# A change to a kernel

A Trainium2 kernel in raw Bass. Each change is traced through the code before it is run; then its result is given, and at the end why.

## The inputs

From the reference program:

~~~python
D_MODEL = 1024
BATCH = 1
SEQ = 512
DEPTH = 2
DEC_BATCH = 8
DEC_SEQ = 1
PAST_LEN = 2048
PAGE_SIZE = 128
PLE_DIM = 256
N_MIXERS = 2
N_A = (DEPTH + 1) // 2
N_B = DEPTH // 2
EPS = 1e-6
ML_HEADS = 4
ML_DV = D_MODEL // ML_HEADS
ML_DK = ML_DV // 2
ML_CHUNK = 64
ML_HK = ML_HEADS * ML_DK
ML_IN = 2 * ML_HK + 2 * D_MODEL + 2 * ML_HEADS
FORGET_BIAS = 3.0
SW_HEADS = 16
SW_KV_HEADS = 4
SW_HD = D_MODEL // SW_HEADS
SW_GROUP = SW_HEADS // SW_KV_HEADS
WINDOW = 128
SW_BLOCK = WINDOW
SW_IN = (SW_HEADS + 2 * SW_KV_HEADS) * SW_HD
ROPE_THETA = 10000.0
D_FF = 2816
CONV_W = 3
kernel_name = "hybrid_mlstm_swa_convffn_decode_step"
_drawn_inputs = setup_inputs
def setup_inputs(seed: int = 0) -> dict:
    key = jax.random.key(seed)
    ks = iter(jax.random.split(key, 32))
    def nrm(shape, scale=1.0):
        return jax.random.normal(next(ks), shape, jnp.float32) * scale
    nbuf = min(WINDOW, PAST_LEN)
    D = D_MODEL
    return {
        "x_prompt": nrm((BATCH, SEQ, D)),
        "x_sample": nrm((DEC_BATCH, DEC_SEQ, D)),
        "p_prompt": nrm((DEPTH, BATCH, SEQ, PLE_DIM)),
        "p_sample": nrm((DEPTH, DEC_BATCH, DEC_SEQ, PLE_DIM)),
        "state_mlstm_C": nrm((N_A, DEC_BATCH, ML_HEADS, ML_DK, ML_DV)),
        "state_mlstm_n": nrm((N_A, DEC_BATCH, ML_HEADS, ML_DK)),
        "state_mlstm_m": nrm((N_A, DEC_BATCH, ML_HEADS)),
        "cache_swa_k": nrm((N_B, DEC_BATCH, nbuf, SW_KV_HEADS, SW_HD)),
        "cache_swa_v": nrm((N_B, DEC_BATCH, nbuf, SW_KV_HEADS, SW_HD)),
        "state_conv": nrm((DEPTH, DEC_BATCH, CONV_W - 1, 2 * D_FF)),
        "g_pre_mix": 1.0 + nrm((DEPTH, D), 0.02),
        "g_post_mix": 1.0 + nrm((DEPTH, D), 0.02),
        "g_pre_ffn": 1.0 + nrm((DEPTH, D), 0.02),
        "g_post_ffn": 1.0 + nrm((DEPTH, D), 0.02),
        "g_ple": 1.0 + nrm((DEPTH, D), 0.02),
        "ml_w_in": nrm((N_A, D, ML_IN), D ** -0.5),
        "ml_b_gate": nrm((N_A, 2 * ML_HEADS), 0.1) + jnp.repeat(jnp.array([0.0, FORGET_BIAS], jnp.float32), ML_HEADS),
        "ml_w_out": nrm((N_A, D, D), D ** -0.5),
        "sw_w_in": nrm((N_B, D, SW_IN), D ** -0.5),
        "sw_sinks": nrm((N_B, SW_HEADS), 0.5),
        "sw_w_out": nrm((N_B, SW_HEADS * SW_HD, D), (SW_HEADS * SW_HD) ** -0.5),
        "ffn_w_up": nrm((DEPTH, D, 2 * D_FF), D ** -0.5),
        "ffn_conv_w": nrm((DEPTH, CONV_W, 2 * D_FF), CONV_W ** -0.5),
        "ffn_conv_b": nrm((DEPTH, 2 * D_FF), 0.02),
        "ffn_w_down": nrm((DEPTH, D_FF, D), D_FF ** -0.5),
        "ple_w_proj": nrm((DEPTH, PLE_DIM, D), PLE_DIM ** -0.5),
        "ple_w_gate": nrm((DEPTH, D, D), D ** -0.5),
    }
def setup_inputs(seed=0):
    import zlib
    import numpy as np
    out = dict(_drawn_inputs(seed))
    spreads = {}
    factors = {'g_post_ffn': 3.377, 'g_ple': 200.0, 'sw_sinks': 8.0}
    for name, (base, spread) in spreads.items():
        noise = np.random.default_rng([zlib.crc32(name.encode()), seed]).standard_normal(out[name].shape)
        drawn = base * np.exp(spread * noise) if base else spread * noise
        out[name] = __import__('jax').numpy.asarray(drawn.astype(out[name].dtype))
    for name, factor in factors.items():
        out[name] = (out[name] * factor).astype(out[name].dtype)
    return out
~~~

## The kernel

This version passes the check below. Parts that the changes do not touch are left out, as marked.

~~~python
from contextlib import ExitStack
import concourse.bass as bass
from concourse import mybir
F32 = mybir.dt.float32
F32R = mybir.dt.float32r
BF16 = mybir.dt.bfloat16
ALU = mybir.AluOpType
ACT = mybir.ActivationFunctionType
AXX = mybir.AxisListType.X
P = 128
D = 1024
KT = D // P
SEQ, DEC = 512, 8
T = SEQ + DEC
HT = T // 2
NL = 2
# ... lines 17 to 19 left out
NB = SEQ // P
# ... lines 21 to 35 left out
NGAIN = NL * 5 * KT
SPLIT = 3
# ... lines 38 to 56 left out
for _s in ORDER:
    CHUNK0[_s] = _c
    for _k in range(COUNT[_s]):
# ... lines 60 to 63 left out
        elif _s[:2] == "up" and SPLIT <= _k < 2 * SPLIT:
            _slot = NRING + _k - SPLIT
# ... lines 66 to 72 left out
        _c += 1
READ0, YREAD0, ACC0, SUM, MA0 = {}, {}, {}, {}, {}
_r = _y = _a = _n = _m = 0
# ... lines 76 to 84 stand in the diff
        _m += SPLIT
    if _s == "qkv":
        _a += 1 + KT
# ... lines 88 to 91 left out
        "ple1": 9 * KT + 4 * NB + 1}
SQ0 = {"kv": 0, "up0": KT, "ple0": 3 * KT, "up1": 5 * KT, "ple1": 7 * KT}
ADD0 = {"mout": 0, "down0": 2 * KT, "sout": 4 * KT, "down1": 6 * KT}
# ... lines 95 to 102 stand in the diff
C_SEL = 5 * P
C_THREE = C_SEL + NH * P
C_EYE = C_THREE + DEC
# ... lines 106 to 117 left out
def build(nc, g):
    with ExitStack() as ctx:
# ... lines 120 to 154 left out
        cg = sb("cg", [P, T])
        cv = sb("cv", [P, T])
        rotated = at("rotated", [P, 2, T], sb.top)
        sq = sb("sq", [P, 2, T])
        acc = sb("acc", [P, T])
        rstd = sb("rstd", [P, T])
# ... lines 161 to 164 left out
        gains = front[:, 0:NGAIN].rearrange("p (l n k) -> p l n k", l=NL, n=5)
# ... lines 166 to 172 left out
        ones = const[:, C_ONES:C_ONES + P]
# ... lines 174 to 186 left out
        y_down = at("y_down", [P, KT, T], xL_at)
# ... lines 188 to 286 left out
        sums = psum("sums", [P, 2, 512])
# ... lines 288 to 301 left out
        s_mm, s_read = sem("chunk_done"), sem("tile_read")
        s_eps, s_h = sem("eps_set"), sem("embedding_added")
        s_xh, s_xr, s_sq, s_squ = sem("x_high"), sem("x_ready"), sem("squared"), sem("squares_summed")
        s_acc, s_ss, s_root, s_rootp = sem("acc_done"), sem("sum_ready"), sem("root_ready"), sem("pre_root_ready")
        s_yr, s_dve, s_act = sem("y_read"), sem("dve_step"), sem("act_step")
        s_ma, s_pw, s_pwr = sem("first_half_done"), sem("p_product"), sem("p_product_read")
# ... lines 308 to 312 left out
        s_c1, s_update, s_added = sem("conv_second"), sem("update_ready"), sem("update_added")
# ... lines 314 to 350 left out
        def tokens(q):
            return slice(q * HT, (q + 1) * HT)
# ... lines 353 to 358 left out
        def halves(ap):
            return ap.rearrange("p (q t) -> p q t", q=2)
# ... lines 361 to 460 left out
        def update(k):
            return cv[:, k % 2 * HT:(k % 2 + 1) * HT]
        def band_and_sinks(pool):
# ... lines 464 to 483 left out
            for dst, src in ((kc[:, :, :, 0:WINDOW], g.kc_in), (vc[:], g.vc_in)):
                pool.dma_start(dst, src).then_inc(s_cache, 16)
# ... lines 486 to 517 left out
        def _(pool):
# ... lines 519 to 595 left out
            for layer in range(NL):
                up, down, ple = f"up{layer}", f"down{layer}", f"ple{layer}"
# ... lines 598 to 615 left out
                if layer == 0:
                    pool.wait_ge(s_mm, CHUNK0["ple0"] + 1 + NEXTRA)
                    nc.gpsimd.memset(qpad[:], 0.0).then_inc(s_qz, 1)
                    for dst, src in ((sinks[:], g.sinks), (cos_t[:], g.cos_t), (sin_t[:], g.sin_t)):
                        pool.dma_start(dst, src).then_inc(s_swc, 16)
# ... lines 621 to 628 left out
                    pool.wait_ge(s_ss, SUM["qkv", 0])
                    nc.gpsimd.memset(acc[:], 0.0).then_inc(s_acc, 1)
# ... lines 631 to 636 left out
        def _(act):
            chain = Chain(act, s_act)
            def high(stage, k):
# ... lines 640 to 642 left out
                nc.scalar.activation(wH[j][:, 0:n], raw[j][:, 0:n], ACT.Copy).then_inc(s_high, 1)
# ... lines 644 to 646 left out
            def root(stage, q, dst):
                act.wait_ge(s_ss, SUM[stage, q])
                nc.scalar.activation(dst[:, tokens(q)], sums[:, q, 0:HT], ACT.Sqrt, bias=eps[:, 0:1],
                                     scale=1.0 / D).then_inc(s_root, 1)
            def pre_root(stage, q):
                act.wait_ge(s_squ, KT + PREROOT[stage, q])
                nc.scalar.activation(rstd[:, tokens(q)], sums[:, q, 0:HT], ACT.Sqrt, bias=eps[:, 0:1],
                                     scale=1.0 / (32 * D if (stage, q) in GROUPED else D)).then_inc(s_rootp, 1)
            def group_sums(stage, q):
                act.wait_ge(s_psum, GROUPED[stage, q])
                nc.scalar.activation(square(stage, q, 0), sums[:, q, 0:HT], ACT.Copy).then_inc(s_psumr, 1)
            def inputs(stage, k, q, layer, norm):
                act.wait_ge(s_added, ADD0[POST[stage]] + KT * q + k + 1)
# ... lines 660 to 666 stand in the diff
                    else:
                        act.wait_ge(s_mm, CHUNK0[stage] + COUNT[stage])
                    src, k, acc0 = bank(stage, c)[:, q, 0:HT], c, ACC0[stage] + 1
                else:
                    if q == 0:
                        act.wait_ge(s_ma, MA0[stage] + c + 1)
# ... lines 673 to 679 stand in the diff
            def first_high(c, half):
                act.wait_ge(s_raw[c] if half else s_raw0[c], 16)
                part = slice(half * HALF, (half + 1) * HALF)
                nc.scalar.activation(wH[c][:, part], raw[c][:, part], ACT.Copy).then_inc(s_high if half else s_high0, 1)
# ... lines 684 to 688 left out
            for k in range(KT):
# ... lines 690 to 701 left out
                nc.scalar.activation(xH[:, k, :], h[:, k, :], ACT.Copy,
                                     scale=gains[:, 0, G_PRE_MIX, k:k + 1]).then_inc(s_xh, 1)
# ... lines 704 to 707 left out
            nc.scalar.activation(gpart[:], sums[:, 0, 0:HT], ACT.Copy).then_inc(s_gpart, 1)
            high("kv", 3)
            act.wait_ge(s_squ, KT)
            nc.scalar.activation(halves(rstd[:]), sums[:, :, 0:HT], ACT.Sqrt, bias=eps[:, 0:1],
                                 scale=1.0 / D).then_inc(s_root, 1)
            for c in range(COUNT["kv"]):
# ... lines 714 to 720 left out
                if c == 4:
                    act.wait_ge(s_rows, 1)
                    nc.scalar.activation(srow[:], srow[:], ACT.Exp).then_inc(s_rexp, 1)
                    nc.scalar.activation(erow, brow[:], ACT.Exp, scale=-1.0).then_inc(s_rexp, 1)
# ... lines 725 to 735 left out
            def decays(n):
# ... lines 737 to 743 left out
                for j in range(NB):
                    block = slice(j * P, j * P + P)
                    last = nc.scalar.activation(prob[:, n % 2, block], cg[:, block], ACT.Exp, bias=acol[:, j, n:n + 1])
                last.then_inc(s_expd, 1)
            def numerators(n):
                for b in range(NB):
                    if b % 2 == 0:
                        act.wait_ge(s_den, 2 * n + b // 2 + 1)
                    nc.scalar.activation(ytok[n % 2][:, b, :], num_bank(b)[:, 0:DV], ACT.Copy,
                                         scale=rden[:, NB * (n % 2) + b:NB * (n % 2) + b + 1]).then_inc(s_nr, 1)
# ... lines 754 to 756 left out
            def x_high(n):
                act.wait_ge(s_afin, n + 2)
                for k in (2 * n, 2 * n + 1):
                    nc.scalar.activation(xH[:, k, :], o_tile(k), ACT.Copy).then_inc(s_xh, 1)
# ... lines 761 to 780 left out
            def feed_forward(layer, mixer, y, beside):
                up, down, pw, ple = f"up{layer}", f"down{layer}", f"pw{layer}", f"ple{layer}"
                if layer:
                    act.wait_ge(s_out, 16 * STORED_L0)
                for c in range(KT):
                    if c + NRING < KT:
# ... lines 787 to 821 stand in the diff
                def hid_high(p):
                    act.wait_ge(s_gated, FT * layer + p + 1)
                    nc.scalar.activation(touch[:], eps[:], ACT.Copy)
                    nc.scalar.activation(hidH[:, p, :], cv[:], ACT.Copy).then_inc(s_hh, 1)
                for c in range(UP):
                    if c > SPLIT:
                        high(*ahead(up, c + 2))
                    r, dst = c % 2, (cg, cv)[c % 2]
                    if r:
                        act.wait_ge(s_cc, UP * layer + c)
                        nc.scalar.activation(cg[:], cg[:], ACT.Silu).then_inc(s_silu, 1)
# ... lines 833 to 837 left out
                    nc.scalar.activation(dst[:], u[:, r, 2:], ACT.Identity, bias=taps[:, r, 3:4],
                                         scale=taps[:, r, 2:3]).then_inc(s_ca, 1)
                hid_high(FT - 1)
                for c in range(COUNT[down] - 2):
                    high(down, c + 2)
                    if c == 4:
                        act.wait_ge(s_p, 16 * (layer + 1))
                        nc.scalar.activation(pH[:], pin[:], ACT.Copy).then_inc(s_ph, 1)
                    if c % 2:
# ... lines 847 to 853 stand in the diff
                high(pw, 0)
                load_sqrt()
                def p_copy(j):
                    for q in range(2):
                        if j % 4 == 3 and q == 1:
                            act.wait_ge(s_mm, CHUNK0[pw] + j // 4 + 1)
                        else:
                            act.wait_ge(s_pw, 2 * (KT - 1) * layer + 2 * j + q + 1 - j // 4)
# ... lines 862 to 877 stand in the diff
                ple_input(6, 0)
                p_copy(3)
                ple_input(7, 0)
# ... lines 881 to 883 left out
                high(ple, 1)
                ple_input(0, 1)
                p_copy(6)
# ... lines 887 to 897 stand in the diff
                pre_root(ple, 1)
                for c in range(5, KT):
                    high(ple, c)
# ... lines 901 to 903 left out
                def last_sigmoid():
                    for i, piece in enumerate(PIECES):
                        act.wait_ge(s_read, READ0[ple] + KT + i)
                        nc.scalar.activation(sg[3][:, piece], sg[3][:, piece], ACT.Sigmoid).then_inc(s_sig, 1)
                def next_high(c):
                    if layer + 1 < NL:
                        act.wait_ge(s_h, KT * layer + c + 1)
                        nc.scalar.activation(pxH[:, c, :], h[:, c, :], ACT.Copy,
                                             scale=gains[:, layer + 1, G_PRE_MIX, c:c + 1]).then_inc(s_xh, 1)
                        if c >= 2:
                            act.wait_ge(s_acc, ACC0["qkv"] + c)
                        nc.scalar.activation(sq[:, c % 2, :], h[:, c, :], ACT.Square).then_inc(s_psq, 1)
# ... lines 916 to 956 left out
            def turn_read(gi):
# ... lines 958 to 961 left out
                if both_on_act(gi):
                    step = nc.scalar.activation(softT_of(gi)[:, :, n], side[:, :, n], ACT.Copy)
                else:
                    step = nc.scalar.activation(softT_of(gi)[:, 0, n], side[:, 0, n], ACT.Copy)
                step.then_inc(s_tua, 1)
            def att_high(gi):
                act.wait_ge(s_pv, gi + 1)
                nc.scalar.activation(att_part(xH, gi), weighed(gi), ACT.Copy).then_inc(s_xh, 1)
# ... lines 970 to 975 left out
            def x_high_samples(c):
                if c == 5:
                    act.wait_ge(s_satt, 1)
                    nc.scalar.activation(xH[:, :, SEQ:T], att[:, :, SEQ:T], ACT.Copy).then_inc(s_xh, 1)
            for c in range(COUNT["qkv"]):
# ... lines 981 to 990 left out
                if c == 0:
                    act.wait_ge(s_ss, SUM["qkv", 0])
                    nc.scalar.activation(halves(rstd[:]), sums[:, :, 0:HT], ACT.Sqrt, bias=eps[:, 0:1],
                                         scale=1.0 / D).then_inc(s_root, 1)
# ... lines 995 to 1008 left out
        def _(pe):
# ... lines 1010 to 1018 left out
            def half_product(c, w, x, k, q, out, first, last):
                wh, wl = (t[SLOT[c]][:, w * P:w * P + P] for t in (wH, wL))
                nc.tensor.matmul(out, wh, x[0][:, k, tokens(q)], start=first, stop=False)
                nc.tensor.matmul(out, wh, x[1][:, k, tokens(q)], start=False, stop=False)
                return nc.tensor.matmul(out, wl, x[0][:, k, tokens(q)], start=False, stop=last)
            def weights_ready(c):
                pe.wait_ge(s_low, c + 1)
            def chunk(stage, k0, x, fresh=False, between=lambda k: None):
# ... lines 1027 to 1029 left out
                for k in range(KT):
# ... lines 1031 to 1033 left out
                    if k < KT - 1:
                        between(k)
                mm.then_inc(s_mm, 1)
            def free_after(stage, k0):
                r = READ0[stage]
                if stage == "kv":
                    if k0 == SPLIT:
                        pe.wait_ge(s_gread, 1)
                    else:
                        pe.wait_ge(s_read, r + (k0 - 3 if k0 < SPLIT + 3 else k0 - 1))
                elif stage[:2] == "up" or stage[:3] == "ple":
                    pe.wait_ge(s_read, r + (k0 - 2 if k0 < SPLIT + 2 else k0 - 1))
                elif r + k0 >= 2:
                    pe.wait_ge(s_read, r + k0 - 1)
            def square_group(stage, q, part):
                pe.wait_ge(s_sq, SQ0[stage] + KT * q + 4 * part + 4)
                if part == 0:
                    pe.wait_ge(s_root, ROOT[POST[stage], q])
                for j in range(4):
                    mm = nc.tensor.matmul(sums[32 * j:32 * j + 32, q, 0:HT], ones[:, 0:32], square(stage, q, 4 * part + j),
                                          start=(part == 0), stop=(part == 1), skip_group_check=True)
                if part:
                    mm.then_inc(s_psum, 1)
            def square_sum(stage, q):
                if (stage, q) in GROUPED:
                    pe.wait_ge(s_psumr, GROUPED[stage, q])
                else:
                    pe.wait_ge(s_root, ROOT[POST[stage], q])
# ... lines 1062 to 1081 stand in the diff
                    j = 2 * (k % 2) + q
                    mm = nc.tensor.matmul(sums[32 * j:32 * j + 32, 0, 0:HT], wg[:, k, :], h[:, k, tokens(q)],
                                          start=(k < 2), stop=(k >= KT - 2), skip_group_check=True)
                return mm
            def first_product(c, k, w, xpart, start=False):
                for q in range(2):
                    nc.tensor.matmul(bank("kv", c)[:, q, 0:HT], w[SLOT[c]][:, k * P:k * P + P], xpart[:, k, tokens(q)],
# ... lines 1089 to 1249 left out
            def mixer_units(stage, q, between):
                for k0 in range(KT):
# ... lines 1252 to 1258 left out
                    if n >= 4:
                        pe.wait_ge(s_yr, YREAD0[stage] + n - 3)
# ... lines 1261 to 1264 left out
                    for k in range(KT):
# ... lines 1266 to 1272 left out
                        if q == 1:
                            between(k0, k)
                    mm.then_inc(s_mm if q else s_ma, 1)
                    if q == 0:
                        between(k0)
            def first_half(stage, c, freed, between=lambda k: None):
                weights_ready(CHUNK0[stage] + c)
                pe.wait_ge(*freed)
                out = bank(stage, c)[:, 0, 0:HT]
                for k in range(KT):
                    if c == 0:
                        pe.wait_ge(s_xr, XSET[stage] + k + 1)
                    mm = half_product(CHUNK0[stage] + c, k, X, k, 0, out, k == 0, k == KT - 1)
                    between(k)
                mm.then_inc(s_ma, 1)
            def second_half(stage, c, k0, k1):
                out = bank(stage, c)[:, 1, 0:HT]
                for k in range(k0, k1):
                    if c == 0:
                        pe.wait_ge(s_xr, XSET[stage] + KT + k + 1)
                    mm = half_product(CHUNK0[stage] + c, k, X, k, 1, out, k == 0, k == KT - 1)
                if k1 == KT:
                    mm.then_inc(s_mm, 1)
# ... lines 1296 to 1302 left out
            def feed_forward(layer, mixer, beside):
                up, down, pw, ple = f"up{layer}", f"down{layer}", f"pw{layer}", f"ple{layer}"
                mixer_units(mixer, 0, beside)
                def between(c, k):
                    if (c, k) == (0, 4):
# ... lines 1308 to 1328 stand in the diff
                d0, hid = CHUNK0[down], (hidH, hidL)
                for k0 in range(KT - 1):
                    for part in range(2):
                        c = d0 + 2 * k0 + part
# ... lines 1333 to 1335 left out
                        if part == 0:
                            if k0 < 2:
                                pe.wait_ge(s_read, READ0[up] + UP - 1 + k0)
                            else:
                                pe.wait_ge(s_yr, YREAD0[down] + k0 - 1)
                        for k in range(DKH):
                            mm = product(c, k, hid, part * DKH + k, bank(down, k0), k == 0 and part == 0,
                                         k == DKH - 1 and part == 1)
                        mm.then_inc(s_mm, 1)
                pe.wait_ge(s_yr, YREAD0[down] + KT - 2)
                for q in range(2):
                    out = bank(down, KT - 1)[:, q, 0:HT]
                    for part in range(2):
# ... lines 1349 to 1351 left out
                        for k in range(DKH):
                            mm = half_product(c, k, hid, part * DKH + k, q, out, k == 0 and part == 0,
                                              k == DKH - 1 and part == 1)
                            if q == 1 and part == 0 and k == 4:
                                y_sum(down, 0)
# ... lines 1357 to 1360 left out
                pe.wait_ge(s_pr, layer + 1)
                for j in range(KT):
                    c, jj = CHUNK0[pw] + j // 4, j % 4
                    if jj == 0:
                        weights_ready(c)
                    for q in range(2):
                        if j >= 2:
                            pe.wait_ge(s_pwr, 2 * KT * layer + 2 * (j - 2) + q + 1)
# ... lines 1369 to 1381 stand in the diff
                square_group(ple, 1, 1)
                for c in range(SPLIT):
                    second_half(ple, c, 4, 5)
                square_sum(ple, 1)
                for c in range(SPLIT):
                    second_half(ple, c, 5, KT)
                for c in range(SPLIT, KT):
# ... lines 1389 to 1394 left out
            def turn_values():
# ... lines 1396 to 1402 left out
                for i in range(2):
                    mm = nc.tensor.transpose(sums[0:DEC, 0, i * P:i * P + P], vs[:, i, SEQ:T], ident)
# ... lines 1405 to 1484 left out
            def sample_turn():
                pe.wait_ge(s_spn, 2)
                nc.tensor.transpose(side[:, 0, 0:P], sp[:, 0:P], ident)
                nc.tensor.matmul(side[:, 0, P:2 * P], ones, spd, start=True, stop=True).then_inc(s_spt, 1)
# ... lines 1489 to 1499 left out
            def first_chunks():
# ... lines 1501 to 1512 left out
                pe.wait_ge(s_acc, ACC0["qkv"] + KT + 1)
                pe.wait_ge(s_rootp, PREROOT["ple0", 1])
                for q in range(2):
                    mm = nc.tensor.matmul(sums[:, q, 0:HT], ones, acc[:, tokens(q)], start=True, stop=True)
                mm.then_inc(s_ss, 1)
# ... lines 1518 to 1567 left out
        def _(dve):
            chain = Chain(dve, s_dve)
            def low(stage, k):
                c = CHUNK0[stage] + k
                j, n = SLOT[c], depth(c) * P
                dve.wait_ge(s_high, c + 1)
                nc.vector.tensor_tensor(wL[j][:, 0:n], raw[j][:, 0:n], wH[j][:, 0:n].bitcast(F32),
                                        ALU.subtract).then_inc(s_low, 1)
            def invert(rows, scratch):
                blocks = rows.shape[-1] // 32
                whole = 32 * blocks
                blocked, turned = (t[:, 0:whole].rearrange("p (b t) -> p b t", t=32) for t in (rows, scratch))
                column = turned[:, :, 0:1]
                chain.did(nc.vector.transpose(turned, blocked))
                chain.did(nc.vector.reciprocal(rows[:, whole:], rows[:, whole:]))
                dve.wait_ge(s_dve, chain.n)
                chain.link(nc.vector.reciprocal(column, column))
                chain.link(nc.vector.transpose(blocked, column.to_broadcast([P, blocks, 32])))
            def one_over(stage, q, dst, scratch):
                dve.wait_ge(s_root, ROOT[stage, q])
                invert(dst, scratch)
# ... lines 1589 to 1599 stand in the diff
                tiles = square(stage, 0, 0), square(stage, 0, 1)
                if part < 2:
                    early, late = sg[part], squares_ple[:, half * part:half * part + half, :].rearrange("p k t -> p (k t)")
                    dve.wait_ge(s_sq, SQ0[stage] + KT)
                    chain.did(nc.vector.tensor_tensor(early, early, late, ALU.add))
                    return
                dve.wait_ge(s_dve, chain.n)
                if part == 2:
                    chain.did(nc.vector.tensor_tensor(sg[0], sg[0], sg[1], ALU.add))
                else:
                    nc.vector.tensor_tensor(tiles[0], tiles[0], tiles[1], ALU.add).then_inc(s_fold, 1)
            def x_low(stage, k, q, layer, norm):
                dve.wait_ge(s_xh, XSET[stage] + KT * q + k + 1)
                nc.vector.scalar_tensor_tensor(out=xL[:, k, tokens(q)], in0=h[:, k, tokens(q)],
# ... lines 1614 to 1628 stand in the diff
                                                ).then_inc(s_added, 1)
                    if k >= 2:
                        x_low(pre, k - 2, q, layer, g_pre)
                return step
            def scaled_read(stage, c, dst, rows=P, scale=1.0):
                dve.wait_ge(s_mm, CHUNK0[stage] + c + 1)
                nc.vector.scalar_tensor_tensor(out=halves(dst), in0=bank(stage, c)[0:rows, :, 0:HT], scalar=scale,
                                               in1=halves(rstd[0:rows, :]), op0=ALU.mult, op1=ALU.mult
                                               ).then_inc(s_read, 1)
                dve.wait_ge(s_read, READ0[stage] + c + 1)
            def first_read(stage, c, dst):
                dve.wait_ge(s_ma, MA0[stage] + c + 1)
                nc.vector.tensor_tensor(dst[:, tokens(0)], bank(stage, c)[:, 0, 0:HT], rstd[:, tokens(0)], ALU.mult)
            def second_read(stage, c, dst):
                dve.wait_ge(s_mm, CHUNK0[stage] + c + 1)
                nc.vector.tensor_tensor(dst[:, tokens(1)], bank(stage, c)[:, 1, 0:HT], rstd[:, tokens(1)], ALU.mult
                                        ).then_inc(s_read, 1)
                dve.wait_ge(s_read, READ0[stage] + c + 1)
            def add_unit(stage, c, q):
                dve.wait_ge(s_yr, YREAD0[stage] + KT * q + c + 1)
                dve.wait_ge(s_acc, ACC0[stage] + 1 + KT * q + c)
                nc.vector.tensor_tensor(acc[:, tokens(q)], acc[:, tokens(q)], sq[:, c % 2, tokens(q)], ALU.add
                                        ).then_inc(s_acc, 1)
            def clear_acc():
                nc.vector.memset(acc[:], 0.0).then_inc(s_acc, 1)
# ... lines 1654 to 1660 left out
            nc.vector.tensor_tensor(wg[:, :, 0:2 * NH], gatein[:, 0:GIN].rearrange("p (k m) -> p k m", k=KT),
                                    gains[:, 0, G_PRE_MIX, :].unsqueeze(2).to_broadcast([P, KT, 2 * NH]), ALU.mult
                                    ).then_inc(s_wg, 1)
            for k in range(KT):
# ... lines 1665 to 1670 left out
                nc.vector.scalar_tensor_tensor(out=xL[:, k, :], in0=h[:, k, :], scalar=gains[:, 0, G_PRE_MIX, k:k + 1],
# ... lines 1672 to 1680 left out
            nc.vector.tensor_tensor(squares[:, 0, :], squares[:, 0, :], squares[:, 1, :], ALU.add).then_inc(s_sqadd, 1)
# ... lines 1682 to 1717 left out
            def turn_blocks(group, n0, n1):
                for n in range(n0, n1):
                    a, b = divmod(n, 4)
                    rows, features = slice(32 * b, 32 * b + 32), slice(32 * a, 32 * a + 32)
                    if group == 0:
                        dst = ktok[rows, :, :, features].rearrange("p j n f -> p n j f")
                        src = kvq[features, 0:NH, 0:SEQ].rearrange("p n (j b t) -> p b n j t", b=4, t=32)[:, b]
                    else:
                        i, m = 4 * group, 2 * (group - 1)
                        dst = vtok[rows, :, m:m + 2, 0:2 * P].rearrange("p j n (h a f) -> p a n h j f", h=2, f=32)[:, a]
                        src = kvq[features, i:i + 4, 0:SEQ].rearrange("p (n h) (j b t) -> p b n h j t", h=2, b=4, t=32)[:, b]
# ... lines 1729 to 1819 left out
            def states(n, j0=0, j1=NB):
                for j in range(j0, j1):
                    dve.wait_ge(s_cf, NB * n + j + 1)
                    after = state[j] if j < NB - 1 else cfin[:, n, :]
                    if j == 0:
                        step = nc.vector.tensor_copy(after, num_bank(j))
                    else:
                        dve.wait_ge(s_state, NB * n + j)
                        step = nc.vector.scalar_tensor_tensor(out=after, in0=state[j - 1], scalar=wcol[:, NB + j - 1, n:n + 1],
                                                              in1=num_bank(j), op0=ALU.mult, op1=ALU.add)
                    step.then_inc(s_state, 1)
# ... lines 1831 to 1851 left out
            for c in range(COUNT["qo"]):
                if c == COUNT["qo"] - 1:
                    dve.wait_ge(s_snum, DEC)
                    nc.vector.tensor_copy(stok[:], sums[0:STOK, 1, 0:DV]).then_inc(s_stok, 1)
# ... lines 1856 to 1910 left out
            low("mout", 2)
# ... lines 1912 to 1915 left out
            def feed_forward(layer, mixer, y, beside):
                up, down, pw, ple = f"up{layer}", f"down{layer}", f"pw{layer}", f"ple{layer}"
                for c in range(KT):
                    beside(c)
                    if c + NRING < KT:
                        low(mixer, c + NRING)
                    if c < KT - 1:
                        add_unit(mixer, c, 0)
                dve.wait_ge(s_cw, 32 * (layer + 1))
                for j in range(CW - 1):
                    chain.did(nc.vector.tensor_tensor(prev[:, :, j, :], prev[:, :, j, :],
                                                      convw[:, :, j:j + 1].to_broadcast([P, UP, DEC]), ALU.mult))
# ... lines 1928 to 1934 stand in the diff
                add_unit(mixer, 0, 1)
                step(2, 0)
                add_unit(mixer, 1, 1)
                step(3, 0)
                step(4, 0)
                add_unit(mixer, 2, 1)
                low(up, 0)
                step(5, 0)
                add_unit(mixer, 3, 1)
                step(6, 0)
                low(up, 1)
                step(7, 0)
                add_unit(mixer, 4, 1)
                step(8, 0)
                step(9, 0)
# ... lines 1950 to 1960 stand in the diff
                low(up, 3)
                pre_one_over(up, 1)
                def read_up(c):
# ... lines 1964 to 1967 left out
                def conv(c):
                    r, dst = c % 2, (cg, cv)[c % 2]
# ... lines 1970 to 1972 left out
                    nc.vector.tensor_tensor(dst[:, SEQ:], dst[:, SEQ:], prev[:, c, 0, :], ALU.add)
                    nc.vector.scalar_tensor_tensor(out=dst[:, 0:SEQ], in0=ur[:, 1:SEQ + 1], scalar=taps[:, r, 1:2],
                                                   in1=dst[:, 0:SEQ], op0=ALU.mult, op1=ALU.add).then_inc(s_c1, 1)
# ... lines 1976 to 1978 left out
                    nc.vector.scalar_tensor_tensor(out=dst[:, 0:SEQ], in0=ur[:, 0:SEQ], scalar=taps[:, r, 0:1],
                                                   in1=dst[:, 0:SEQ], op0=ALU.mult, op1=ALU.add).then_inc(s_cc, 1)
                    if r:
                        dve.wait_ge(s_silu, FT * layer + c // 2 + 1)
                        dve.wait_ge(s_cc, UP * layer + c + 1)
                        nc.vector.tensor_tensor(cv[:], cg[:], cv[:], ALU.mult).then_inc(s_gated, 1)
# ... lines 1985 to 1988 left out
                for c in range(UP):
                    read_up(c)
                    if c == 0:
                        low(up, 4)
                        low(up, 5)
                    if c > SPLIT:
                        low(*ahead(up, c + 2))
# ... lines 1996 to 1998 left out
                for c in range(COUNT[down] - 2):
                    low(down, c + 2)
# ... lines 2001 to 2003 left out
                    if c % 2:
                        k = c // 2
                        dve.wait_ge(s_yr, YREAD0[down] + k + 1)
                        dve.wait_ge(s_acc, ACC0[down] + k + 1)
                        nc.vector.tensor_tensor(acc[:], acc[:], sq[:, k % 2, :], ALU.add).then_inc(s_acc, 1)
                low(pw, 0)
                dve.wait_ge(s_yr, YREAD0[down] + KT)
# ... lines 2011 to 2029 stand in the diff
                for c in range(2):
                    first_read(ple, c, sg[c])
                low(ple, 3)
# ... lines 2033 to 2035 left out
                low(ple, 4)
                gate_read(2)
                low(ple, 5)
# ... lines 2039 to 2041 left out
                def embed_square(c):
                    dve.wait_ge(s_psq, c + 1)
                    dve.wait_ge(s_acc, ACC0["qkv"] + c + 1)
                    nc.vector.tensor_tensor(acc[:], acc[:], sq[:, c % 2, :], ALU.add).then_inc(s_acc, 1)
                def gated_sum(c):
# ... lines 2047 to 2049 left out
                    dve.wait_ge(s_pwr, 2 * KT * layer + 2 * c + 2)
                    nc.vector.tensor_tensor(cv[:], sg[c % 4], pwo[:, c, :], ALU.mult).then_inc(s_side, 1)
                    dve.wait_ge(s_side, KT * layer + c + 1)
                    nc.vector.tensor_tensor(h[:, c, :], h[:, c, :], cv[:], ALU.add).then_inc(s_h, 1)
                    if not last:
# ... lines 2055 to 2057 left out
                        nc.vector.scalar_tensor_tensor(out=pxL[:, c, :], in0=h[:, c, :],
                                                       scalar=gains[:, layer + 1, G_PRE_MIX, c:c + 1],
                                                       in1=pxH[:, c, :].bitcast(F32), op0=ALU.mult, op1=ALU.subtract
                                                       ).then_inc(s_xr, 1)
                def last_chunk():
                    n, c = KT * (layer + 1), KT - 1
                    def read(i):
                        piece, q = PIECES[i], int(i > 0)
                        from0 = slice(piece.start - HT * q, piece.stop - HT * q)
                        if i == 0:
                            dve.wait_ge(s_ma, MA0[ple] + SPLIT + 1)
                        if i == 1:
                            dve.wait_ge(s_mm, CHUNK0[ple] + KT)
                        nc.vector.tensor_tensor(sg[3][:, piece], bank(ple, c)[:, q, from0], rstd[:, piece], ALU.mult
# ... lines 2072 to 2076 left out
                    def add(i):
                        piece = PIECES[i]
                        dve.wait_ge(s_side, n + i)
                        nc.vector.tensor_tensor(h[:, c, piece], h[:, c, piece], cv[:, piece], ALU.add).then_inc(s_h, 1)
# ... lines 2081 to 2139 left out
            def turned_values():
# ... lines 2141 to 2145 left out
                nc.vector.tensor_copy(vnew[:], sums[0:DEC, 0, 0:2 * P]).then_inc(s_vtr, 1)
# ... lines 2147 to 2209 left out
            def normalise(gi):
# ... lines 2211 to 2214 left out
                for c in range(4):
                    at0 = (1, 3 * HD + 1)[c % 2]
                    keys = soft_of(gi)[:, c // 2, at0 + lo:at0 + 3 * HD]
                    step = nc.vector.tensor_scalar(keys, keys, sm[:, k, 1, c:c + 1], None, ALU.mult)
                    if c % 2:
                        step.then_inc(s_norm, 1)
# ... lines 2221 to 2323 left out
def kernel(**inputs):
# ... lines 2325 to 2331 left out
    both = lambda x, y: _features(np, np.concatenate([x, y], axis=0))
# ... lines 2333 to 2347 left out
    for layer in range(NL):
# ... lines 2349 to 2358 left out
    gains = np.stack([a[n] for n in ("g_pre_mix", "g_post_mix", "g_pre_ffn", "g_post_ffn", "g_ple")], axis=1)
# ... lines 2360 to 2392 left out
    aps = {k: nc.dram_tensor(f"in_{k}", v.shape, mybir.dt.from_np(v.dtype), kind="ExternalInput").ap()
           for k, v in data.items()}
    aps.update({k: nc.dram_tensor(f"out_{k}", v, F32, kind="ExternalOutput").ap() for k, v in outs.items()})
    aps["s_rows"] = nc.dram_tensor("s_rows", (NH, 3 * DEC), F32, kind="Internal").ap()
    aps["v_rows"] = nc.dram_tensor("v_rows", (DEC, NH * DV), F32, kind="Internal").ap()
    aps["m_rows"] = nc.dram_tensor("m_rows", (NH, SEQ), F32, kind="Internal").ap()
# ... lines 2399 to 2416 left out
~~~

## The check

Each version is built for the chip and then run in the instruction-level simulator with its race detector on. The run must end, and the outputs must be finite and agree with the reference within bounds. A version can fail by a data race, a semaphore race, a deadlock, NaN or inf, wrong values, a read of memory that it has not written, or a refusal by the build. The simulator fills memory that was never written with NaN and refuses most reads of bytes that still belong to an earlier tile.

## Change 1, to the kernel above

~~~diff
--- before.py
+++ after.py
@@ -76,9 +76,9 @@
 for _s in ORDER:
     READ0[_s], YREAD0[_s], ACC0[_s], MA0[_s] = _r, _y, _a, _m
     if _s in ("mout", "sout"):
-        _y, _a, _m = _y + 2 * KT, _a + 2 * KT, _m + KT
+        _y, _a, _m = _y + 2 * KT, _a + 2 * KT + 1, _m + KT
     elif _s[:4] == "down":
-        _y, _a, _m = _y + KT + 1, _a + KT + 1, _m + 1
+        _y, _a, _m = _y + KT + 1, _a + KT + 2, _m + 1
     elif _s[:2] != "pw":
         _r += COUNT[_s]
     if _s[:2] == "up" or _s[:3] == "ple":
@@ -95,8 +95,8 @@
 ROOT = {("kv", 0): 1, ("mout", 0): 2, ("mout", 1): 3, ("down0", 0): 4, ("down0", 1): 5, ("qkv", 0): 6,
         ("sout", 0): 7, ("sout", 1): 8, ("down1", 0): 9, ("down1", 1): 10}
 PREROOT = {(s, q): 2 * i + q + 1 for i, s in enumerate(("up0", "ple0", "up1", "ple1")) for q in range(2)}
-FOLDED = {sq: n + 1 for n, sq in enumerate(sq for sq in PREROOT if sq[1] == 0)}
-GROUPED = {sq: n + 1 for n, sq in enumerate(sq for sq in PREROOT if sq[1] == 1)}
+FOLDED = {sq: n + 1 for n, sq in enumerate(sq for sq in PREROOT if sq[0][:2] == "up" or sq[1] == 0)}
+GROUPED = {sq: n + 1 for n, sq in enumerate(sq for sq in PREROOT if sq[0][:2] != "up" and sq[1])}
 POST = {"up0": "mout", "ple0": "down0", "up1": "sout", "ple1": "down1"}
 G_PRE_MIX, G_POST_MIX, G_PRE_FFN, G_POST_FFN, G_PLE = range(5)
 C_IDENT, C_ONES, C_CAUSAL, C_BAND = 0, P, 2 * P, 3 * P
@@ -660,7 +660,7 @@
                 nc.scalar.activation(xH[:, k, tokens(q)], h[:, k, tokens(q)], ACT.Copy,
                                      scale=gains[:, layer, norm, k:k + 1]).then_inc(s_xh, 1)
                 nc.scalar.activation(square(stage, q, k), h[:, k, tokens(q)], ACT.Square).then_inc(s_sq, 1)
-            def y_unit(stage, y, c, q):
+            def y_unit(stage, y, c, q, layer, norm):
                 if stage[:4] == "down":
                     if q == 0:
                         act.wait_ge(s_ma, MA0[stage] + 1)
@@ -673,7 +673,7 @@
                     else:
                         act.wait_ge(s_mm, CHUNK0[stage] + c + 1)
                     src, k, acc0 = unit_bank(stage, c, q), c, ACC0[stage] + 1 + KT * q
-                nc.scalar.activation(y[:, k, tokens(q)], src, ACT.Copy)
+                nc.scalar.activation(y[:, k, tokens(q)], src, ACT.Copy, scale=gains[:, layer, norm, k:k + 1])
                 if k >= 2:
                     act.wait_ge(s_acc, acc0 + k - 1)
                 nc.scalar.activation(sq[:, k % 2, tokens(q)], src, ACT.Square).then_inc(s_yr, 1)
@@ -787,35 +787,34 @@
                         high(mixer, c + NRING)
                     if c == KT - 2:
                         load_sqrt()
-                    y_unit(mixer, y, c, 0)
+                    y_unit(mixer, y, c, 0, layer, G_POST_MIX)
                     beside(c)
                 root(mixer, 0, cg)
-                y_unit(mixer, y, 0, 1)
-                y_unit(mixer, y, 1, 1)
+                y_unit(mixer, y, 0, 1, layer, G_POST_MIX)
+                y_unit(mixer, y, 1, 1, layer, G_POST_MIX)
                 inputs(up, 0, 0, layer, G_PRE_FFN)
                 inputs(up, 1, 0, layer, G_PRE_FFN)
-                y_unit(mixer, y, 2, 1)
+                y_unit(mixer, y, 2, 1, layer, G_POST_MIX)
                 high(up, 0)
                 inputs(up, 2, 0, layer, G_PRE_FFN)
                 inputs(up, 3, 0, layer, G_PRE_FFN)
-                y_unit(mixer, y, 3, 1)
+                y_unit(mixer, y, 3, 1, layer, G_POST_MIX)
                 high(up, 1)
                 inputs(up, 4, 0, layer, G_PRE_FFN)
-                y_unit(mixer, y, 4, 1)
+                y_unit(mixer, y, 4, 1, layer, G_POST_MIX)
                 inputs(up, 5, 0, layer, G_PRE_FFN)
                 high(up, 2)
                 inputs(up, 6, 0, layer, G_PRE_FFN)
-                y_unit(mixer, y, 5, 1)
+                y_unit(mixer, y, 5, 1, layer, G_POST_MIX)
                 inputs(up, 7, 0, layer, G_PRE_FFN)
-                y_unit(mixer, y, 6, 1)
-                y_unit(mixer, y, 7, 1)
+                y_unit(mixer, y, 6, 1, layer, G_POST_MIX)
+                y_unit(mixer, y, 7, 1, layer, G_POST_MIX)
                 root(mixer, 1, cg)
                 pre_root(up, 0)
                 for k in range(KT):
                     inputs(up, k, 1, layer, G_PRE_FFN)
                     if k == 2:
                         high(up, 3)
-                group_sums(up, 1)
                 pre_root(up, 1)
                 high(up, 4)
                 high(up, 5)
@@ -847,7 +846,8 @@
                         k = c // 2
                         act.wait_ge(s_mm, CHUNK0[down] + c + 1)
                         src = bank(down, k)[:, :, 0:HT]
-                        nc.scalar.activation(halves(y_down[:, k, :]), src, ACT.Copy)
+                        nc.scalar.activation(halves(y_down[:, k, :]), src, ACT.Copy,
+                                             scale=gains[:, layer, G_POST_FFN, k:k + 1])
                         if k >= 2:
                             act.wait_ge(s_acc, ACC0[down] + k)
                         nc.scalar.activation(halves(sq[:, k % 2, :]), src, ACT.Square).then_inc(s_yr, 1)
@@ -862,16 +862,16 @@
                         nc.scalar.activation(pwo[:, j, tokens(q)], p_bank(j)[:, q, 0:HT], ACT.Copy).then_inc(s_pwr, 1)
                 def ple_input(k, q):
                     inputs(ple, k, q, layer, G_PLE)
-                y_unit(down, y_down, KT - 1, 0)
+                y_unit(down, y_down, KT - 1, 0, layer, G_POST_FFN)
                 root(down, 0, cg)
                 for k in range(3):
                     ple_input(k, 0)
                 high(pw, 1)
-                y_unit(down, y_down, KT - 1, 1)
+                y_unit(down, y_down, KT - 1, 1, layer, G_POST_FFN)
                 ple_input(3, 0)
                 p_copy(0)
+                ple_input(4, 0)
                 root(down, 1, cg)
-                ple_input(4, 0)
                 p_copy(1)
                 p_copy(2)
                 ple_input(5, 0)
@@ -887,11 +887,10 @@
                 high(ple, 2)
                 ple_input(1, 1)
                 p_copy(7)
-                for k in range(2, 5):
+                for k in range(2, KT - 1):
                     ple_input(k, 1)
                 pre_root(ple, 0)
-                for k in range(5, KT):
-                    ple_input(k, 1)
+                ple_input(KT - 1, 1)
                 high(ple, 3)
                 group_sums(ple, 1)
                 high(ple, 4)
@@ -1062,20 +1061,13 @@
                     pe.wait_ge(s_fold, FOLDED[stage, q])
                 nc.tensor.matmul(sums[:, q, 0:HT], ones, square(stage, q, 0), start=True, stop=True).then_inc(s_squ, 1)
             def y_sum(stage, q):
-                whole = q == 0
-                n = KT if q == 0 or stage[:4] == "down" else 2 * KT - 1
+                n = KT + q if stage[:4] == "down" else KT + KT * q
                 pe.wait_ge(s_acc, ACC0[stage] + 1 + n)
                 if q == 0:
                     pe.wait_ge(s_root, ROOT[stage, 0] - 1)
                     if stage[:4] == "down":
                         pe.wait_ge(s_rootp, PREROOT["up" + stage[4], 1])
-                mm = nc.tensor.matmul(sums[:, q, 0:HT], ones, acc[:, tokens(q)], start=True, stop=whole)
-                if whole:
-                    mm.then_inc(s_ss, 1)
-                    return
-                pe.wait_ge(s_yr, YREAD0[stage] + (KT * (q + 1) if stage[:4] != "down" else KT + q))
-                nc.tensor.matmul(sums[:, q, 0:HT], ones, sq[:, (KT - 1) % 2, tokens(q)], start=False, stop=True
-                                 ).then_inc(s_ss, 1)
+                nc.tensor.matmul(sums[:, q, 0:HT], ones, acc[:, tokens(q)], start=True, stop=True).then_inc(s_ss, 1)
             X = (xH, xL)
             def gate_parts(k):
                 for q in range(2):
@@ -1308,21 +1300,19 @@
                         y_sum(mixer, 0)
                 mixer_units(mixer, 1, between)
                 y0 = YREAD0[mixer]
-                first_half(up, 0, (s_yr, y0 + (15 if layer else 13)),
-                           lambda k: y_sum(mixer, 1) if k == 1 else square_sum(up, 0) if k == 3 else None)
+                def norm_sums(k):
+                    if k == 3:
+                        y_sum(mixer, 1)
+                        square_sum(up, 0)
+                first_half(up, 0, (s_yr, y0 + (15 if layer else 13)), norm_sums)
                 first_half(up, 1, (s_yr, y0 + 15))
                 first_half(up, 2, (s_yr, y0 + 16))
-                for k in range(4):
+                for k in range(6):
                     for c in range(SPLIT):
                         second_half(up, c, k, k + 1)
-                square_group(up, 1, 0)
-                square_group(up, 1, 1)
-                for c in range(2):
-                    second_half(up, c, 4, 5)
                 square_sum(up, 1)
-                second_half(up, 2, 4, 5)
                 for c in range(SPLIT):
-                    second_half(up, c, 5, KT)
+                    second_half(up, c, 6, KT)
                 for c in range(SPLIT, UP):
                     free_after(up, c)
                     chunk(up, c, X)
@@ -1369,13 +1359,17 @@
                         for k in range(EKT):
                             mm = half_product(c, EKT * jj + k, (pH, pL), k, q, p_bank(j)[:, q, 0:HT], k == 0, k == EKT - 1)
                         mm.then_inc(s_mm if jj == 3 and q == 1 else s_pw, 1)
-                    if j == 0:
+                    if j == 1:
                         y_sum(down, 1)
                 yd = YREAD0[down]
                 first_half(ple, 0, (s_yr, yd + KT - 1))
                 first_half(ple, 1, (s_pwr, 2 * KT * (layer + 1)))
-                first_half(ple, 2, (s_pwr, 2 * KT * (layer + 1)), lambda k: square_sum(ple, 0) if k == 0 else None)
-                for k in range(4):
+                first_half(ple, 2, (s_pwr, 2 * KT * (layer + 1)))
+                second_half(ple, 0, 0, 1)
+                square_sum(ple, 0)
+                for c in range(1, SPLIT):
+                    second_half(ple, c, 0, 1)
+                for k in range(1, 4):
                     for c in range(SPLIT):
                         second_half(ple, c, k, k + 1)
                 square_group(ple, 1, 0)
@@ -1589,11 +1583,12 @@
             def pre_one_over(stage, q):
                 dve.wait_ge(s_rootp, PREROOT[stage, q])
                 invert(rstd[:, tokens(q)], cg[:, tokens(q)])
-            def fold_squares(stage, q):
+            def fold_squares(stage, q, between=lambda: None):
                 dve.wait_ge(s_sq, SQ0[stage] + KT * q + KT)
                 tiles = squares_up[int(stage[2])][:, KT * q:KT * q + KT, :]
                 for n in (4, 2):
                     chain.link(nc.vector.tensor_tensor(tiles[:, 0:n, :], tiles[:, 0:n, :], tiles[:, n:2 * n, :], ALU.add))
+                between()
                 nc.vector.tensor_tensor(tiles[:, 0, :], tiles[:, 0, :], tiles[:, 1, :], ALU.add).then_inc(s_fold, 1)
             def fold_embedding_squares(stage, part):
                 half = KT // 4
@@ -1614,15 +1609,14 @@
                                                scalar=gains[:, layer, norm, k:k + 1],
                                                in1=xH[:, k, tokens(q)].bitcast(F32), op0=ALU.mult, op1=ALU.subtract
                                                ).then_inc(s_xr, 1)
-            def residual(post, pre, y, layer, g_post, g_pre):
+            def residual(post, pre, y, layer, g_pre):
                 def step(k, q):
                     n = ADD0[post] + KT * q
                     if k < KT:
                         if n + k >= 2:
                             dve.wait_ge(s_added, n + k - 1)
-                        nc.vector.scalar_tensor_tensor(
-                            out=update(k), in0=y[:, k, tokens(q)], scalar=gains[:, layer, g_post, k:k + 1],
-                            in1=cg[:, tokens(q)], op0=ALU.mult, op1=ALU.mult).then_inc(s_update, 1)
+                        nc.vector.tensor_tensor(update(k), y[:, k, tokens(q)], cg[:, tokens(q)], ALU.mult
+                                                ).then_inc(s_update, 1)
                     if 1 <= k <= KT:
                         dve.wait_ge(s_update, n + k)
                         nc.vector.tensor_tensor(h[:, k - 1, tokens(q)], h[:, k - 1, tokens(q)], update(k - 1), ALU.add
@@ -1928,7 +1922,7 @@
                 dve.wait_ge(s_dve, chain.n)
                 chain.link(nc.vector.tensor_tensor(prev[:, :, 0, :], prev[:, :, 0, :], prev[:, :, 1, :], ALU.add))
                 add_unit(mixer, KT - 1, 0)
-                step = residual(mixer, up, y, layer, G_POST_MIX, G_PRE_FFN)
+                step = residual(mixer, up, y, layer, G_PRE_FFN)
                 one_over(mixer, 0, cg[:, tokens(0)], rstd[:, tokens(0)])
                 step(0, 0)
                 step(1, 0)
@@ -1950,11 +1944,12 @@
                 low(up, 2)
                 add_unit(mixer, 5, 1)
                 add_unit(mixer, 6, 1)
-                fold_squares(up, 0)
+                fold_squares(up, 0, lambda: add_unit(mixer, KT - 1, 1))
                 dve.wait_ge(s_pad, layer + 1)
                 one_over(mixer, 1, cg[:, tokens(1)], rstd[:, tokens(1)])
                 for k in range(KT + 2):
                     step(k, 1)
+                fold_squares(up, 1)
                 pre_one_over(up, 0)
                 for c in range(2):
                     first_read(up, c, u[:, c, 2:])
@@ -2011,19 +2006,24 @@
                 dve.wait_ge(s_acc, ACC0[down] + KT)
                 nc.vector.tensor_tensor(acc[:, tokens(0)], acc[:, tokens(0)], sq[:, (KT - 1) % 2, tokens(0)], ALU.add
                                         ).then_inc(s_acc, 1)
-                step = residual(down, ple, y_down, layer, G_POST_FFN, G_PLE)
+                step = residual(down, ple, y_down, layer, G_PLE)
                 one_over(down, 0, cg[:, tokens(0)], rstd[:, tokens(0)])
                 for k in range(KT + 2):
                     step(k, 0)
+                    if k == 5:
+                        dve.wait_ge(s_yr, YREAD0[down] + KT + 1)
+                        dve.wait_ge(s_acc, ACC0[down] + KT + 1)
+                        nc.vector.tensor_tensor(acc[:, tokens(1)], acc[:, tokens(1)], sq[:, (KT - 1) % 2, tokens(1)], ALU.add
+                                                ).then_inc(s_acc, 1)
                     if k == 6:
                         low(pw, 1)
                 one_over(down, 1, cg[:, tokens(1)], rstd[:, tokens(1)])
                 for k in range(KT + 2):
                     step(k, 1)
-                    if k < 4:
-                        fold_embedding_squares(ple, k)
-                    if k in (1, 3, 4):
-                        low(ple, {1: 0, 3: 1, 4: 2}[k])
+                    if k in (0, 2, 3):
+                        low(ple, {0: 0, 2: 1, 3: 2}[k])
+                    if 4 <= k < KT:
+                        fold_embedding_squares(ple, k - 4)
                 def gate_read(c):
                     (scaled_read if c > 1 else second_read)(ple, c, sg[c % 4])
                 pre_one_over(ple, 0)
~~~

### Trace

1. The diff, in order.
- `_a` grows by one for mixers (2*KT+1) and downs (KT+2). `FOLDED` gains up,1; `GROUPED` loses it.
- ACT `y_unit` and the down copies take `scale=gains[...]`; `group_sums(up, 1)` goes.
- ACT `ple_input(4, 0)` now precedes `root(down, 1)`, and `pre_root(ple, 0)` follows input 6 of q=1.
- PE `y_sum` is one matmul; its wait on `s_yr` and its read of `sq` go.
- PE up: `y_sum(mixer, 1)` and `square_sum(up, 0)` come at k=3, and `square_group(up)` goes.
- PE pw loop: `y_sum(down, 1)` moves from after j=0 to after j=1. `square_sum(ple, 0)` moves after one second-half step.
- DVE: `fold_squares` gets `between` and runs for up,1; the update is a `tensor_tensor`; there are added adds for mixer unit 7, q=1 and down unit 7, q=1; embedding folds move to k=4..7 and the `low(ple, ·)` calls come earlier.

2. `s_acc` counts. For the mixer, clear 1 plus 16 adds gives 17 = 2*KT+1. `add_unit(mixer, 7, 1)` waits for ACC0+1+8+7 = ACC0+16, which is clear plus 15 adds. `y_sum(mixer, 1)` has n=16 and waits for ACC0+17. For down, there is clear, seven whole adds (k=0..6), q0 of unit 7 and q1 of unit 7, 10 in all; n=9 waits for ACC0+10. The new add waits for ACC0+9, which is met. The counts agree.

3. Fold numbering. `FOLDED` becomes up0,0:1; up0,1:2; ple0,0:3; up1,0:4; up1,1:5; ple1,0:6. DVE increments `s_fold` in that order. `GROUPED` is ple0:1, ple1:2, matching the remaining `s_psum` increments. `pre_root(up, 1)` now scales by 1/D, right for an ungrouped sum. In `square_sum(up, 1)` the wait `ROOT[mixer, 1]` covers the previous reader of `sums[:, 1]`.

4. Values. `y` holds gain*product while `Square` still takes `src`, so the norm sees unscaled data. The update y*cg equals the old y*gain*cg up to rounding. ACT Copy with a [P,1] gains scale already appears for `xH`, and the DVE operands are SBUF tensors. Nothing illegal is seen.

5. Can the up part deadlock? PE at k=3 of `first_half(up, 0)` waits for the add of unit 7, which waits for `s_yr` from `y_unit(mixer, 7, 1)`. ACT reaches that after `inputs(up, 7, 0)`, needing step(8, 0), which DVE does earlier. `y_unit` 7 waits for acc0+6, the add of unit 5, which DVE issues before the fold. PE has finished the mixer units. No cycle.

6. `sq` reuse. PE no longer reads `sq`; the DVE add does. The next ACT writer of `sq` comes after `root`, which waits for `s_ss`, behind `y_sum` and so behind the full `s_acc`. That closes it.

7. Can the down part deadlock? DVE at k=5, q=0 waits for `s_yr` = YREAD0+9. By then x_low(3) has already required `ple_input(3, 0)`, and ACT issues `y_unit(down, y_down, KT - 1, 1)` before it. PE's `y_sum(down, 1)` then passes, `root` follows, and `p_copy(0)` precedes it, so j=2 is released. For ple, fold part 3 comes after step(7, 1), whose x_low(5) needs input 5; ACT issues inputs to 6 before `pre_root(ple, 0)`. PE's `square_sum(ple, 0)` needs only that fold and earlier data. No cycle.

8. The late embedding folds: could ACT squares for q=1 overwrite q=0 squares not yet folded? The `square` helper is left out, so its placement stays open and carries no weight.

9. Which wait left with the `y_sum(down, 1)` move? The old form, after j=0, held `pe.wait_ge(s_yr, YREAD0[stage] + (... else KT + q))`, YREAD0+9: ACT has read both halves of `bank(down, 7)`. PE passed it before issuing j=1. The new form puts an equivalent condition (`s_acc` ACC0+10, behind the same read) after j=1. For j=0 and 1 the loop waits on `s_pr`, on `weights_ready` at jj=0, and on `s_pwr` only `if j >= 2`. Nothing mentions the read of unit 7.

10. Does `p_bank(1)` share banks with `bank(down, 7)`? PSUM has 8 banks per partition, and `sums` takes two, leaving three two-bank pairs. Down units alternate between two pairs: unit k0 waits for `YREAD0 + k0 - 1`, the read of unit k0-2. `p_bank` alternates between two pairs, by the wait on j-2. `first_half(ple, 0)` waits only for yd+7, the read of down unit 6, and not for `s_pwr`; its pair is therefore that of unit 6 and is not a p pair. `first_half(ple, 1)` waits for all `s_pwr`. So the p pairs are the remaining two: the idle third pair and the pair of down unit 7. Since j=0 ran in the passing code before the `s_yr` wait, the fit is `p_bank(0)` = third pair and `p_bank(1)` = the pair of unit 7. The bank helper and lines 1357-1360 are left out, so this rests on the waits.

11. Run it. The q=0 half of unit 7 is safe: `y_sum(down, 0)` waited for the add that follows its read. For q=1, PE finishes the last down chunk, then j=0 (two halves), then j=1, q=0 and q=1. ACT at that time does `root(down, 0)`, three `ple_input` calls that wait for DVE steps, `high(pw, 1)`, and only then reads `bank(down, 7)[:, 1]`. PE's j=1, q=1 matmul with start set overwrites this bank with no semaphore behind the read. The Trainium skill's PSUM page says software must guard by bank and quadrant, since hardware does not arbitrate. Once issued, j=1 can destroy unit 7's second half; the later `s_acc` wait comes too late.

12. Weighing: counts, folds, gains and both wait chains close. The lost guard before j=1 is an unordered PE write against an ACT read of one PSUM bank, in layer 0 already. Wrong values would follow, but the race detector should meet the access first. The remaining doubt is the unseen bank map. The forecast is a data race.

Verdict before the run: it fails with a data race (chance of passing: 21 in 100).

### Result

The version failed with a data race.

~~~text
PsumBankConflict: PSUM bank conflict (core 0): Activation READ(tile0) and the earlier PE WRITE(tile0) both use PSUM bank 1, partitions 0-31, and nothing orders them: the earlier instruction is PE instruction #4881 and engine Activation is only synchronized with PE instructions through #4862.
Prior Instruction I-7735 :  PE Matmult out=[dt.float32@tile0_set+512:[[1024, 128], [1, 260]]] in=[dt.float32r@pH_78_set+260:[[1040, 128], [1, 260]], dt.float32r@wH0_52_set+256:[[1408, 128], [1, 128]]] start_tensor_calc=True stop_tensor_calc=False tile_size=(128, 128) tile_position=(0, 0) 
Current Instruction I-1505 : ACT Activation wait:S[chunk_done]>=92 out=[dt.float32@y_down_81_set+3900:[[4160, 128], [1, 260]]] in=[dt.float32@tile0_set+512:[[1024, 128], [1, 260]], 0, dt.float32@front_71_set+31:[[216, 128], [1, 1]], 0] func=ActivationFunctionType.Copy 
~~~

## Trying a fix

Step 11 found it: `pH` +260 with `wH0` +256 is j=1, q=1 at k=0, `y_down` +3900 is unit 7, q=1, and bank 1 is shared. PE needs `s_yr` at `YREAD0[down] + KT + 1` before j=1; waiting there keeps `y_sum(down, 1)` where the change put it.

~~~diff
--- before.py
+++ after.py
@@ -1352,4 +1352,6 @@
                 for j in range(KT):
                     c, jj = CHUNK0[pw] + j // 4, j % 4
+                    if j == 1:
+                        pe.wait_ge(s_yr, YREAD0[down] + KT + 1)
                     if jj == 0:
                         weights_ready(c)
~~~

The ninth down read is the q=1 half of unit 7, so PE cannot start j=1 until ACT has read that bank. ACT reaches the read through `root(down, 0)`, three inputs and `high(pw, 1)`, none of which needs j=1, so no cycle appears. The moved embedding folds and the new order of `low(ple, ...)` run against left-out helpers and could still hide a second fault, but their printed waits close. Chance of passing: 88 in 100.

The patched version passed the check.

The run confirms that the wait on the ninth down read cures the race in the simulator; the patched version was not run on a chip. It adds more order than needed. "PE needs `s_yr` ... before j=1" is too wide: `y_sum(down, 1)` aside, j=1, q=0 was already guarded by `y_sum(down, 0)`. By the printed code, waiting only before q=1 would serve; the patch holds the q=0 half behind the read as well, as the code before change 1 did.

## Why change 1 failed

The rule, from the message and the Trainium skill's PSUM page: two engines on one bank and quadrant need a semaphore between them. Before change 1, the `s_yr` wait in `y_sum(down, 1)` after j=0 ordered the read before j=1. A chip could give wrong values, because a start matmul that runs before the read replaces unread sums, and an overlap is a collision the hardware does not arbitrate. That is not run.

The trace in hindsight. Steps 9 to 11 decided it; steps 9 and 11 hold, and so does what step 10 says of `p_bank(1)`.

Step 10 inferred the bank map from waits, with the bank helper left out. The message confirms that `p_bank(1)` and `bank(down, 7)` share tile0; it does not show where `p_bank(0)` lies.

Step 8 left the placement of the embedding squares open. The patched version keeps those late folds and passes, which answers the doubt for the simulator only.

To carry over. When a helper that contains waits is moved later or loses one, check each instruction that used to be issued behind those waits for another ordering that covers the same accesses. Here that is the next matmul into a reused PSUM bank and the last read of that bank.
